# A change to a kernel

A Trainium2 kernel in raw Bass. Each change is traced through the code before it is run; then its result is given, and at the end why.

## The inputs

From the reference program:

~~~python
D_MODEL = 2048
BATCH = 1
SEQ = 256
DEPTH = 1
CHUNK = 64
HEAD_DIM = 64
A_Q_HEADS = D_MODEL // 2 // HEAD_DIM
A_KV_HEADS = A_Q_HEADS // 8
A_GROUP = A_Q_HEADS // A_KV_HEADS
A_WINDOW = 128
A_WINDOW_CHUNKS = A_WINDOW // CHUNK
B_HEADS = D_MODEL // 2 // HEAD_DIM
B_LEFT_CHUNKS = 8
B_REL_CLIP = 256
T5_BUCKETS = 32
T5_MAX_DIST = 128
D_FF = -(-8 * D_MODEL // (3 * 256)) * 256
A_QW = A_Q_HEADS * HEAD_DIM
A_KVW = A_KV_HEADS * HEAD_DIM
B_W = B_HEADS * HEAD_DIM
IN_COLS = A_QW + 2 * A_KVW + 3 * B_W + 2 * D_MODEL
EPS = 1e-6
NEG = -1e30
kernel_name = 'hybrid_swa_sink_chunk_relbias_block'
_drawn_inputs = setup_inputs
def setup_inputs(seed: int = 0) -> dict:
    key = jax.random.key(seed)
    ks = jax.random.split(key, 17)
    def nrm(k, shape, scale):
        return jax.random.normal(k, shape, jnp.float32) * scale
    return {
        'x': nrm(ks[0], (BATCH, SEQ, D_MODEL), 1.0),
        'norm_mix_g': 1.0 + nrm(ks[1], (DEPTH, D_MODEL), 0.02),
        'w_in': nrm(ks[2], (DEPTH, D_MODEL, IN_COLS), D_MODEL ** -0.5),
        'q_norm_a': 1.0 + nrm(ks[3], (DEPTH, HEAD_DIM), 0.02),
        'k_norm_a': 1.0 + nrm(ks[4], (DEPTH, HEAD_DIM), 0.02),
        'sink_a': nrm(ks[5], (DEPTH, A_Q_HEADS), 1.0),
        't5_bias': nrm(ks[6], (T5_BUCKETS, A_Q_HEADS), 0.3),
        'q_norm_b': 1.0 + nrm(ks[7], (DEPTH, HEAD_DIM), 0.02),
        'k_norm_b': 1.0 + nrm(ks[8], (DEPTH, HEAD_DIM), 0.02),
        'rel_bias_b': nrm(ks[9], (DEPTH, B_HEADS, 2 * B_REL_CLIP + 1), 0.3),
        'w_branch_a': nrm(ks[10], (DEPTH, A_QW, D_MODEL), A_QW ** -0.5),
        'w_branch_b': nrm(ks[11], (DEPTH, B_W, D_MODEL), B_W ** -0.5),
        'w_out': nrm(ks[12], (DEPTH, D_MODEL, D_MODEL), D_MODEL ** -0.5),
        'norm_ffn_g': 1.0 + nrm(ks[13], (DEPTH, D_MODEL), 0.02),
        'w_ffn_gate': nrm(ks[14], (DEPTH, D_MODEL, D_FF), D_MODEL ** -0.5),
        'w_ffn_up': nrm(ks[15], (DEPTH, D_MODEL, D_FF), D_MODEL ** -0.5),
        'w_ffn_down': nrm(ks[16], (DEPTH, D_FF, D_MODEL), D_FF ** -0.5),
    }
def setup_inputs(seed=0):
    import zlib
    import numpy as np
    out = dict(_drawn_inputs(seed))
    spreads = {}
    factors = {'norm_mix_g': 8.0,
     'q_norm_a': 8.0,
     'k_norm_a': 8.0,
     'sink_a': 8.0,
     'q_norm_b': 8.0,
     'k_norm_b': 8.0,
     'norm_ffn_g': 3.788}
    for name, (base, spread) in spreads.items():
        noise = np.random.default_rng([zlib.crc32(name.encode()), seed]).standard_normal(out[name].shape)
        drawn = base * np.exp(spread * noise) if base else spread * noise
        out[name] = __import__('jax').numpy.asarray(drawn.astype(out[name].dtype))
    for name, factor in factors.items():
        out[name] = (out[name] * factor).astype(out[name].dtype)
    return out
~~~

## The kernel

This version passes the check below. Parts that the changes do not touch are left out, as marked.

~~~python
from contextlib import ExitStack
import numpy as np
import concourse.bass as bass
from concourse import mybir
F32 = mybir.dt.float32
F32R = mybir.dt.float32r
ACT = mybir.ActivationFunctionType
ALU = mybir.AluOpType
AX = mybir.AxisListType
P = 128
COLS = 512
GROUP = COLS // P
HD = 64
PIECE_KT = 2
CHUNK_KT = 4
# ... lines 16 to 19 left out
UNIT_KT = 4
UNIT = UNIT_KT * COLS
# ... lines 22 to 29 left out
class Job:
    def __init__(self, kind, n, weight, row0, col0, cols, kts, lhs, kt0, pair):
# ... lines 32 to 34 left out
        self.weight, self.row0, self.col0, self.cols = weight, row0, col0, cols
        self.kts, self.pieces = kts, kts // PIECE_KT
        self.lhs, self.kt0 = lhs, kt0
# ... lines 38 to 44 left out
def stepped(a, b, i, deep=True):
    j = Job(a.kind, a.n + (b.n - a.n) * i, a.weight, a.row0, a.col0 + (b.col0 - a.col0) * i, a.cols, a.kts, a.lhs,
            a.kt0, a.pair)
# ... lines 48 to 52 left out
    if a.set is not None:
# ... lines 54 to 56 left out
        j.before = stepped(a.before, b.before, i, False)
    return j
def plan(d, qa, kva, qb):
# ... lines 60 to 63 left out
    def job(kind, n, weight, row0, col0, cols, kts, lhs, kt0, pair=None):
        if pair is None:
            pair = turn[0]
            turn[0] ^= 1
        jobs.append(Job(kind, n, weight, row0, col0, cols, kts, lhs, kt0, pair))
# ... lines 69 to 96 left out
        j.before = last_of.get(j.pair)
# ... lines 98 to 108 left out
class Unit:
    def __init__(self, panel, name, raw, kt0):
        self.panel, self.name, self.raw, self.kt0 = panel, name, raw, kt0
        self.index = self.hi = self.lo = 0
class Panel:
    def __init__(self, n, kind, col, kts, prev):
        self.n, self.kind, self.col, self.kts, self.prev = n, kind, col, kts, prev
        self.block = self.block_slot = self.row = self.down = 0
        self.unit, self.order = {}, []
        self.slot, self.landed = {}, {}
    def add_unit(self, name, raw, kt0):
        self.unit[name] = Unit(self, name, raw, kt0)
    def add_products(self):
# ... lines 122 to 124 left out
        rest = self.kts // UNIT_KT - 2
        for half in range(2):
            for i in range(rest):
                name = f"N{2 * half + i}"
                self.add_unit(name, name, (2 + i) * UNIT_KT)
# ... lines 130 to 140 left out
class Load:
    def __init__(self, panel, name, half, kt0):
        self.panel, self.name, self.half, self.kt0 = panel, name, half, kt0
# ... lines 144 to 147 left out
def plan_panels(kt, ff_cols, d_cols, first_index):
    last_out = Panel(-1, "out", d_cols - 1, kt, None)
    for i in range(kt // UNIT_KT):
        last_out.add_unit(f"O{i}", f"O{i}", i * UNIT_KT)
    panels = []
    def panel(kind, col, kts):
        panels.append(Panel(len(panels), kind, col, kts, panels[-1] if panels else None))
        panels[-1].add_products()
        return panels[-1]
# ... lines 157 to 167 left out
    for p in panels:
        short = p.kind == "down" and p.col == 0 and p.kts < kt
        for name in SHORT_ORDER if short else ORDER if p.n else FIRST_ORDER:
            owner = p.prev if name[-1] == "-" else last_out if name[0] == "O" else p
            if name[0:2] in owner.unit:
                p.order.append(owner.unit[name[0:2]])
        if p is panels[-1]:
            p.order += [p.unit[name] for name in ("N2", "N3") if name in p.unit]
        for u in p.order:
            u.index = index
            index += 1
    return last_out, panels
def plan_splits(units, first_out, pieces):
    hi = [first_out, pieces - 2, pieces, None]
    lo = [first_out, pieces - 2, pieces]
    for u in units:
        if u.panel.n == 1 and hi[-1] is None:
            hi[-1] = pieces
        u.hi = min((i for i in range(HI_SLOTS) if hi[i] is not None), key=lambda i: hi[i])
        u.lo = min(range(LO_SLOTS), key=lambda i: lo[i])
        u.hi_after, u.lo_after = hi[u.hi], lo[u.lo]
        hi[u.hi] = lo[u.lo] = u.index + 1
def plan_loads(units, first_free):
    loads, held, count = [], [None] * QUAD_SLOTS, [0] * QUAD_SLOTS
    needs = {"M1": ("11",), "M5": ("12",), "M6": ("22",), "M2": ("21",)}
    where = {"11": (0, 0), "12": (1, 0), "21": (0, UNIT_KT), "22": (1, UNIT_KT)}
    for u in units:
        for name in needs.get(u.name, (u.name,) if u.name[0] in "NO" else ()):
            half, kt0 = where.get(name) or (int(u.name[1]) // 2 if u.name[0] == "N" else 0, u.kt0)
            loads.append(Load(u.panel, name, half, kt0))
# ... lines 198 to 205 left out
    for load in loads:
        slot = min(range(QUAD_SLOTS), key=lambda i: first_free[i] if held[i] is None else last_use(held[i]))
        load.slot = slot
        if held[slot] is not None:
            load.freed = ("sum", held[slot].panel) if held[slot].name == "11" else ("lo", last_use(held[slot]))
        held[slot] = load
        count[slot] += 1
        load.panel.slot[load.name] = slot
        load.panel.landed[load.name] = 16 * count[slot]
    return loads
def build(nc, x, norm_mix_g, w_in, q_norm_a, k_norm_a, sink_a, t5_bias, q_norm_b, k_norm_b, rel_bias_b,
          w_branch_a, w_branch_b, w_out, norm_ffn_g, w_ffn_gate, w_ffn_up, w_ffn_down, onehot, out):
    _, S, D = x.shape
    T = S // P
    KT = D // P
    NB = D // COLS
# ... lines 222 to 224 left out
    KVH = KVA // HD
# ... lines 226 to 232 left out
    PIECES = jobs[-1].piece0 + jobs[-1].pieces
    last_out, panels = plan_panels(KT, w_ffn_gate.shape[2] // COLS, NB, PIECES)
    units = [u for panel in panels for u in panel.order]
    loads = plan_loads(units, [PIECES - 2 * RAW_SLOTS + 2 * slot + 2 for slot in range(RAW_SLOTS)] + [0, 1])
    SETS = 2 + max(j.set for j in jobs if j.set is not None)
# ... lines 238 to 242 left out
    with ExitStack() as ctx:
# ... lines 244 to 252 left out
        def sem(name):
            return ctx.enter_context(nc.semaphore(name))
# ... lines 255 to 301 left out
        part = at("part", [P, T, 2 * COLS], F32, o_gate)
# ... lines 303 to 336 left out
        bank = [ctx.enter_context(nc.psum_tensor(f"bank{i}", [P, COLS], F32)) for i in range(8)]
        S_BANK, T_BANK = 4, 6
# ... lines 339 to 342 left out
        piece_used = sem("piece_used")
# ... lines 344 to 368 left out
        xT_ready = sem("xT_ready")
        heads_ready = sem("heads_ready")
        q_ss_ready = sem("q_ss_ready")
        q_rs_ready = sem("q_rs_ready")
        heads_normed = sem("heads_normed")
        turned = sem("turned")
        qk_ready = sem("qk_ready")
        v_ready = sem("v_ready")
        scores_ready = sem("scores_ready")
        scores_read = sem("scores_read")
        top_ready = sem("top_ready")
        exp_ready = sem("exp_ready")
        prob_ready = sem("prob_ready")
        prob_turned = sem("prob_turned")
        probT_ready0 = sem("probT_ready0")
        probT_ready1 = sem("probT_ready1")
        o_summed = sem("o_summed")
        o_hi = sem("o_hi")
        o_ready = sem("o_ready")
        ga_ready = sem("ga_ready")
        ga_open = sem("ga_open")
        gb_open = sem("gb_open")
        branch_a_gated = sem("branch_a_gated")
        branch_b_gated = sem("branch_b_gated")
        merged = sem("merged")
        rows_hi = sem("rows_hi")
        mT_ready = sem("mT_ready")
        fT_ready = sem("fT_ready")
        quad_landed = [sem(f"quad_landed{i}") for i in range(QUAD_SLOTS)]
# ... lines 398 to 403 stand in the diff
        q_summed = sem("q_summed")
        m1_copied = sem("m1_copied")
        m5_copied = sem("m5_copied")
        c_seeded = sem("c_seeded")
        e_seeded = sem("e_seeded")
        x21_ready = sem("x21_ready")
        xs_summed = sem("xs_summed")
        xs_hi_ready = sem("xs_hi_ready")
        xs_ready = sem("xs_ready")
        f21_ready = sem("f21_ready")
        fs_summed = sem("fs_summed")
        fs_hi_ready = sem("fs_hi_ready")
        fs_ready = sem("fs_ready")
        h_stored = sem("h_stored")
        evacuated0 = sem("evacuated0")
        evacuated1 = sem("evacuated1")
        out_added0 = sem("out_added0")
        out_added1 = sem("out_added1")
        h_ready = sem("h_ready")
        gate_open = sem("gate_open")
        gate_ready = sem("gate_ready")
        hidden_ready = sem("hidden_ready")
        lhs = {"x": (xT_hi, xT_lo), "o": (oT_hi, oT_lo), "m": (mT_hi, mT_lo)}
        flhs = {"gu": (xT_hi, xT_lo, xs_hi, xs_lo), "down": (fT_hi, fT_lo, fs_hi, fs_lo)}
        def evacuated(j):
            return {"qk": lambda: (heads_ready, j.set + 1), "kv": lambda: (heads_ready, j.set + 1),
                    "v": lambda: (v_ready, j.n + 1), "ga": lambda: (ga_ready, j.n + 1),
                    "gb": lambda: (gb_open, T * (j.n + 1)), "ba": lambda: (branch_a_gated, T * (j.n + 1)),
                    "bb": lambda: (branch_b_gated, T * (j.n + 1)), "out": lambda: (h_ready, j.n + 1)}[j.kind]()
# ... lines 433 to 438 left out
        def columns(j):
            return bass.ds(j.n * COLS, COLS) if not isinstance(j.n, int) else slice(j.n * COLS, (j.n + 1) * COLS)
        def columns_of(n):
            return slice(n * COLS, (n + 1) * COLS)
        def downs_before(panel):
            return len([p for p in panels if p.kind == "down" and p.n < panel.n])
        def hidden_turned(panel):
            return T * panel.col - panel.block - (panel.block_slot > 0)
        def groups(n):
            return bass.ds(n * GROUP, GROUP) if not isinstance(n, int) else slice(n * GROUP, (n + 1) * GROUP)
        def tokens(t):
            return slice(t * P, (t + 1) * P)
# ... lines 451 to 467 left out
        def sums(panel, name):
            return {"P": 3 * panel.n + 1, "R": 3 * panel.n + 2, "Z": 3 * panel.n + 3}[name]
        def a_bank(panel):
            return bank[0]
        def b_bank(panel):
            return bank[1]
        def c_bank(panel):
            return bank[2 + 2 * ((panel.n + 1) % 2)]
        def e_bank(panel):
            return bank[3 + 2 * ((panel.n + 1) % 2)]
        block = ctx.enter_context(nc.Block())
        @block.sync
        def _(sp):
            x_view = x[0].rearrange("(t p) d -> p t d", p=P)
            out_view = out[0].rearrange("(t p) d -> p t d", p=P)
            def load_chunk(j, q):
                c = j.piece0 // 2 + q
                slot = c % RAW_SLOTS
                if c >= RAW_SLOTS:
                    sp.wait_ge(lo_ready, 2 * (c - RAW_SLOTS) + 2 + j.off)
                w = weights[j.weight]
                rows = slice(j.row0 + q * CHUNK_KT * P, j.row0 + (q + 1) * CHUNK_KT * P)
                src = w[0, rows, bass.ds(j.col0, j.cols)].rearrange("(k p) n -> p k n", p=P)
                dst = raw[:, slot, 0:CHUNK_KT * j.cols].rearrange("p (k n) -> p k n", n=j.cols)
                sp.dma_start(dst, src).then_inc(landed[slot], 16)
            def load_first(j, k):
                width = PIECE_KT * P
                cs = slice(k * width, (k + 1) * width)
                sp.dma_start(x_rows[:, :, cs], x_view[:, :, cs]).then_inc(x_landed[k], 16)
                src = weights[j.weight][0, cs, bass.ds(j.col0, j.cols)].rearrange("(k p) n -> p k n", p=P)
                dst = raw[:, k // 2, k % 2 * PIECE_KT * COLS:(k % 2 + 1) * PIECE_KT * COLS]
                sp.dma_start(dst.rearrange("p (k n) -> p k n", n=COLS), src).then_inc(first_landed[k], 16)
            def load_bias(i):
                b, n = i % 2, i // 2
                slot = i % BIAS_SLOTS
                if i >= BIAS_SLOTS:
                    sp.wait_ge(scores_read, i - BIAS_SLOTS + 1)
# ... lines 505 to 510 left out
                for p0, key0, keys in parts:
                    rows = bass.AP(src.tensor, src.offset + 2 * n * pitch + origin + p0 + key0,
                                   [[1, HP], [pitch, 2], [1, keys]])
                    sp.dma_start(bias[p0:p0 + HP, slot, :, key0:key0 + keys], rows).then_inc(bias_landed[slot], 16)
            def do_job(j):
                for q in range(j.pieces // 2):
                    if j.prev is None:
# ... lines 518 to 522 left out
                    if i >= 0 and i // 2 < NATT:
                        if i == 0:
                            sp.wait_ge(table_stored, 16)
                            sp.wait_ge(masks_ready, 1)
                        load_bias(i // 2)
                if j.kind == "bb" and j.first:
                    sp.wait_ge(o_ready, NATT)
                    sp.dma_start(h[:], x_view).then_inc(h_landed, 16)
            sp.dma_start(mix_rows[:], norm_mix_g[0].rearrange("(k p) -> k p", p=P)).then_inc(mix_landed, 16)
            run(sp, do_job)
            def load_quad(load):
                panel, name, slot, freed = load.panel, load.name, load.slot, load.freed
                if freed is None:
                    if slot < RAW_SLOTS:
                        sp.wait_ge(lo_ready, PIECES - 2 * RAW_SLOTS + 2 * slot + 2)
                    else:
                        sp.wait_ge(piece_used, FIRST_OUT)
                elif freed[0] == "sum":
                    sp.wait_ge(sum_ready, sums(freed[1], "Z"))
                else:
                    sp.wait_ge(lo_ready, freed[1] + 1)
                if panel.kind == "out":
                    w, row0, col0 = w_out, load.kt0 * P, panel.col * COLS
                elif panel.kind == "gu":
                    w, row0 = (w_ffn_gate, w_ffn_up)[load.half], load.kt0 * P
                    col0 = panel.col * COLS
                else:
                    w, row0 = w_ffn_down, (panel.row + load.kt0) * P
                    col0 = (2 * panel.col + load.half) * COLS
                src = w[0, row0:row0 + UNIT_KT * P, col0:col0 + COLS].rearrange("(k p) n -> p k n", p=P)
                sp.dma_start(quad[slot][:].rearrange("p (k n) -> p k n", n=COLS), src).then_inc(quad_landed[slot], 16)
            for load in loads:
                load_quad(load)
            last = panels[-1]
            cs = slice(2 * last.col * COLS, 2 * (last.col + 1) * COLS)
            last_gu = [panel for panel in panels if panel.kind == "gu"][-1]
            sp.wait_ge(piece_used, last_gu.index("M3", "M7") + 1)
            sp.wait_ge(out_added0, 16 * (last.down - last.col))
            sp.wait_ge(out_added1, 16 * (last.down - last.col))
# ... lines 562 to 573 stand in the diff
            def in_order(ins):
                steps[0] += 1
                ins.then_inc(pool_step, 1)
                pool.wait_ge(pool_step, steps[0])
            in_order(nc.gpsimd.memset(ident[:], 0.0))
            nc.gpsimd.affine_select(out=ident[:], in_=ident[:], compare_op=ALU.not_equal, fill=1.0, base=0,
                                    pattern=[[-1, P]], channel_multiplier=1).then_inc(ident_ready, 1)
            in_order(nc.gpsimd.memset(minus_half[:], -0.5))
            pool.dma_start(g_rows[0:KT, :], norm_ffn_g[0].rearrange("(k p) -> k p", p=P)).then_inc(g_landed, 16)
            for r, g in enumerate((q_norm_a, k_norm_a, q_norm_b, k_norm_b)):
                pool.dma_start(g_rows[KT + r:KT + r + 1, :],
                              bass.AP(g.tensor, g.offset, [[HD, 1], [0, 2], [1, HD]])).then_inc(g_landed, 16)
            pool.dma_start(sink[:], bass.AP(sink_a.tensor, sink_a.offset, [[0, P], [1, HA]])).then_inc(sink_landed, 16)
            pool.dma_start(t5[:], t5_bias).then_inc(t5_landed, 16)
            pool.dma_start(t5_hot[:], onehot).then_inc(t5_landed, 16)
            def rsqrt(dst, mean, sums, n, width, ready):
                in_order(nc.gpsimd.tensor_scalar(mean, sums, 1.0 / n, EPS, ALU.mult, ALU.add))
                nc.gpsimd.tensor_tensor(dst, mean, minus_half[:, 0:width], ALU.pow).then_inc(ready, 1)
            pool.wait_ge(x_ss_ready, T)
            rsqrt(x_rs[:], x_ms[:], x_ss[:], D, T, x_rs_ready)
            pool.wait_ge(table_copied, 1)
            pool.dma_start(table, table_sb[:]).then_inc(table_stored, 16)
            for j in (j for j in jobs if j.kind in ("qk", "kv")):
                width = T * (j.cols if j.kind == "qk" else KVA) // HD
                pool.wait_ge(q_ss_ready, j.set + 1)
                if j.set:
                    pool.wait_ge(heads_normed, j.set)
                rsqrt(q_rs[:, 0:width], q_ms[:, 0:width], q_ss[:, 0:width], HD, width, q_rs_ready)
            out_view = out[0].rearrange("(t p) d -> p t d", p=P)
            def store_h(n):
                cs = columns_of(n)
                pool.wait_ge(h_ready, n + 1)
                pool.dma_start(out_view[:, :, cs], h[:, :, cs]).then_inc(h_stored, 16)
            for n in range(NB - 1):
                store_h(n)
            def sum_q(panel):
                pool.wait_ge(quad_landed[panel.slot["22"]], panel.landed["22"])
                pool.wait_ge(sum_ready, sums(panel, "P"))
                pool.dma_start(quad[panel.slot["12"]][:], quad[panel.slot["22"]][:],
                               accum_op=ALU.add).then_inc(q_summed, 16)
            def add_out(panel, half):
                evacuated, added = ((evacuated0, out_added0), (evacuated1, out_added1))[half]
                cs = slice((2 * panel.col + half) * COLS, (2 * panel.col + half + 1) * COLS)
                pool.wait_ge(evacuated, T * (panel.down + 1))
                pool.dma_start(out_view[:, :, cs], evac[:], accum_op=ALU.add).then_inc(added, 16)
            for panel in panels:
# ... lines 620 to 625 left out
                if panel.prev is not None and panel.prev.kind == "down":
# ... lines 627 to 629 left out
        def _(act):
            A = nc.scalar.activation
            def split_hi(j, k):
                p = j.piece0 + k
                c = p // 2
                if j.prev is None:
# ... lines 636 to 640 left out
                w = PIECE_KT * j.cols
                A(w_hi[:, p % SPLIT_SLOTS, 0:w], raw[:, c % RAW_SLOTS, (p % 2) * w:(p % 2 + 1) * w],
                  ACT.Copy).then_inc(hi_ready, 1)
            def out_of_psum(j, dst, cols, func=ACT.Copy, scale=x_rs):
                for t in range(T):
                    ins = A(dst(t), bank[2 * j.pair + t][:, cols], func, scale=scale[:, t:t + 1])
# ... lines 647 to 658 left out
            def turned_to_hi(j, dst, at_group):
                act.wait_ge(turned, j.set + 1)
                for t in range(T):
                    A(dst[:, groups(at_group), tokens(t)], bank[T_BANK + t][:].rearrange("p (k s) -> p k s", k=GROUP),
                      ACT.Copy).then_inc(rows_hi, 1)
            def turned_to_heads(j):
# ... lines 665 to 667 left out
                for t in range(T):
                    if j.kind == "kv":
                        dst, kvs = kT_a[:, :, tokens(t)], KVH
                        scale = g_col[:, 2 * KT + 1:2 * KT + 2]
                    else:
                        dst, kvs = qT[:, groups(j.n), tokens(t)], GROUP
                        if j.n < (QA + QB) // COLS:
                            dst = dst[:, :, ::-1]
# ... lines 676 to 679 left out
                    A(dst, bank[T_BANK + t][:, 0:kvs * P].rearrange("p (k s) -> p k s", k=kvs), ACT.Copy,
                      scale=scale).then_inc(qk_ready, 1)
            def follow(j, k):
                if k == 3 and j.kind in ("qk", "kv", "v", "ga", "gb"):
                    act.wait_ge(piece_used, j.piece0 + j.pieces + j.off)
                if j.kind in ("qk", "kv") and k == 3:
# ... lines 686 to 689 left out
                    if j.kind == "qk":
                        out_of_psum(j, lambda t: side_a[:, t, :], slice(0, COLS)).then_inc(heads_ready, 1)
                    else:
                        out_of_psum(j, lambda t: v_a[:, t, :], slice(KVA, 2 * KVA))
                        out_of_psum(j, lambda t: side_a[:, t, 0:KVA], slice(0, KVA)).then_inc(heads_ready, 1)
                if j.kind in ("qk", "kv") and k == 7:
                    turned_to_heads(j)
                if j.kind == "v" and k == 3:
                    act.wait_ge(table_stored, 16)
                    out_of_psum(j, lambda t: v_b[:, t, columns(j)], slice(0, COLS)).then_inc(v_ready, 1)
                if j.kind == "ga" and k == 3:
                    act.wait_ge(x_turned, KT // PIECE_KT)
                    out_of_psum(j, lambda t: gate_a[:, t, columns(j)], slice(0, COLS)).then_inc(ga_ready, 1)
# ... lines 703 to 736 left out
            def copy_probT(i):
                act.wait_ge(prob_turned, i + 1)
                A(probT[:, i % 2, 0, :], bank[T_BANK][:, 0:3 * P], ACT.Copy).then_inc(probT_ready0, 1)
            def split_o(i):
                act.wait_ge(o_summed, i + 1)
                A(oT_hi[:, (i % 2) * PAIRS + i // 2, :], bank[T_BANK][:, 0:S], ACT.Copy).then_inc(o_hi, 1)
            act.wait_ge(ident_ready, 1)
            A(sink_gap[:, 0, :], ident[:, 0:4], ACT.Copy)
            def do_job(j):
                for k in range(j.pieces):
                    if j.prev is None:
# ... lines 748 to 751 left out
                    if j.prev is jobs[0] and k < T:
# ... lines 753 to 756 left out
                    if j.prev is not None:
# ... lines 758 to 765 left out
            def unit_hi(u):
                panel, slot = u.panel, u.panel.slot[u.raw]
                if u.name in ("M5", "M6", "M4"):
                    act.wait_ge(sum_ready, sums(panel, {"M5": "P", "M6": "R", "M4": "Z"}[u.name]))
# ... lines 770 to 774 left out
                if u.hi == HI_SLOTS - 1:
                    act.wait_ge(xT_ready, KT // PIECE_KT + NB)
                A(u_hi[u.hi][:], quad[slot][:], ACT.Copy).then_inc(hi_ready, 1)
            def gate_opened(panel, t):
# ... lines 779 to 788 left out
                A(side_a[:, t, :], (a_bank, b_bank)[t](panel)[:], ACT.Sigmoid, scale=h_rs[:, t:t + 1]).then_inc(gate_open, 1)
            def evacuate(panel, half, t):
                if t == 0:
                    if half:
# ... lines 793 to 797 left out
                if half:
# ... lines 799 to 803 left out
                which = ((a_bank, b_bank), (c_bank, e_bank))[half][t]
                A(evac[:, t, :], which(panel)[:], ACT.Copy).then_inc((evacuated0, evacuated1)[half], 1)
            def copy_m5(panel):
                act.wait_ge(piece_used, panel.unit["M5"].index + 1)
                if panel.n:
                    act.wait_ge(e_seeded, panel.n)
                A(m5, by_group(e_bank(panel)[:]), ACT.Copy).then_inc(m5_copied, 1)
            def copy_m1(panel):
                act.wait_ge(piece_used, panel.unit["M1"].index + 1)
                before = panel.prev
                if before is None:
# ... lines 815 to 819 left out
                A(b_bank(panel)[:], a_bank(panel)[:], ACT.Copy).then_inc(m1_copied, 1)
            def hidden_hi(panel):
                act.wait_ge(turned, SETS + panel.col + 1)
                if panel.block_slot == 0:
                    if panel.block:
                        act.wait_ge(fs_ready, panel.block)
                    A(f21, by_group(bank[T_BANK + 1][:]), ACT.Copy).then_inc(f21_ready, 1)
                for t in range(1 if panel.block_slot == 0 else T):
                    A(fT_hi[:, groups(panel.block_slot), tokens(t)], by_group(bank[T_BANK + t][:]),
# ... lines 829 to 837 left out
            def first_unit(u):
                panel = panels[0]
# ... lines 840 to 852 left out
            def next_unit(panel, u):
# ... lines 854 to 859 left out
                own = u.panel is panel
                if before.kind == "gu":
                    if u.name == "N2" and not own:
# ... lines 863 to 869 left out
                else:
                    if u.name == "N2" and not own:
# ... lines 872 to 877 left out
            for u in panels[0].order:
                first_unit(u)
            for panel in panels[1:]:
                for u in panel.order:
                    next_unit(panel, u)
        @block.vector
        def _(dve):
# ... lines 885 to 890 left out
            def split_lo(j, k):
                p = j.piece0 + k
                dve.wait_ge(hi_ready, p + 1 + j.off)
                w = PIECE_KT * j.cols
# ... lines 895 to 905 left out
            def scale_h(n, sets):
# ... lines 907 to 910 left out
                for t in range(T):
                    ins = V.tensor_tensor(by_group(staged[:, t, :]), by_group(bank[T_BANK + t][:]),
# ... lines 913 to 922 left out
            def turned_to_lo(dst_hi, dst_lo, at_group, sets_before, ready):
                for t in range(T):
                    dve.wait_ge(rows_hi, T * sets_before + t + 1)
                    V.tensor_tensor(dst_lo[:, groups(at_group), tokens(t)],
                                    bank[T_BANK + t][:].rearrange("p (k s) -> p k s", k=GROUP),
# ... lines 928 to 931 left out
            def add_to_h(j, ready):
                for t in range(T):
                    ins = V.tensor_tensor(h[:, t, columns(j)], bank[2 * j.pair + t][:], h[:, t, columns(j)], ALU.add)
                ins.then_inc(ready, 1)
            def follow(j, k):
                if k == 3 and j.kind in ("ba", "bb", "out"):
                    dve.wait_ge(piece_used, j.piece0 + j.pieces + j.off)
                if j.kind in ("qk", "kv"):
                    nh = NH if j.kind == "qk" else KVH
                    heads = head_view(side_a, nh)
                    if k == 3:
# ... lines 943 to 946 left out
                        V.tensor_reduce(q_ss[:, 0:T * nh], head_view(side_b, nh), AX.X, ALU.add)\
# ... lines 948 to 967 left out
                if j.kind == "bb" and k == 3:
# ... lines 969 to 974 left out
                    V.tensor_tensor(staged[:], side_a[:], side_b[:], ALU.add).then_inc(merged, 1)
                if j.kind == "bb" and k == 5:
                    turned_to_lo(mT_hi, mT_lo, j.n, j.n, mT_ready)
                if j.kind == "out":
# ... lines 979 to 983 left out
                    if k == 6:
# ... lines 985 to 988 left out
                        if j.n == 1:
# ... lines 990 to 992 left out
                            V.tensor_tensor(xs[:, 3, :], xs[:, 1, :], staged[:, 0, :], ALU.add).then_inc(xs_summed, 1)
# ... lines 994 to 996 left out
            def softmax_top(i):
# ... lines 998 to 1004 left out
                for e in range(2):
                    for t in range(T):
# ... lines 1007 to 1010 left out
                        ins = V.tensor_tensor_reduce(out=scores_of(prob[:, s], e, t), in0=scores, in1=tile, scale=1.0,
                                                     scalar=start, op0=ALU.add, op1=ALU.max,
# ... lines 1013 to 1022 left out
            def softmax_scale(i):
                s = i % 2
                dve.wait_ge(exp_ready, 5 * (i + 1))
                in_order(V.tensor_tensor(denom[:, s, :], row_sum[:, s, :], sink_exp[:, s, :], ALU.add))
# ... lines 1027 to 1032 left out
            def copy_probT(i):
                dve.wait_ge(prob_turned, i + 1)
                V.tensor_copy(probT[:, i % 2, 1, :], bank[T_BANK + 1][:, 0:3 * P]).then_inc(probT_ready1, 1)
            def split_o(i):
                dve.wait_ge(o_hi, i + 1)
                at_kt = (i % 2) * PAIRS + i // 2
                V.tensor_tensor(oT_lo[:, at_kt, :], bank[T_BANK][:, 0:S], oT_hi[:, at_kt, :].bitcast(F32),
# ... lines 1040 to 1049 left out
            def do_job(j):
                for k in range(j.pieces):
                    if j.prev is None:
                        gained_to_lo(k)
                    split_lo(j, k)
                    if j.prev is None and k == 6:
# ... lines 1056 to 1062 left out
                    if j.prev is not None:
# ... lines 1064 to 1077 left out
            def unit_lo(u):
                dve.wait_ge(hi_ready, u.index + 1)
                dve.wait_ge(piece_used, u.lo_after)
                V.tensor_tensor(u_lo[u.lo][:], quad[u.panel.slot[u.raw]][:], u_hi[u.hi][:].bitcast(F32),
                                ALU.subtract).then_inc(lo_ready, 1)
            def sum_p(panel):
                dve.wait_ge(quad_landed[panel.slot["12"]], panel.landed["12"])
                dst = quad[panel.slot["11"]][:]
                V.tensor_tensor(dst, dst, quad[panel.slot["12"]][:], ALU.add).then_inc(sum_ready, 1)
            def sum_r(panel):
                dve.wait_ge(quad_landed[panel.slot["22"]], panel.landed["22"])
                dst = quad[panel.slot["11"]][:]
                V.tensor_tensor(dst, dst, quad[panel.slot["22"]][:], ALU.add).then_inc(sum_ready, 1)
            def sum_z(panel):
                dst = quad[panel.slot["21"]][:]
                V.tensor_tensor(dst, dst, quad[panel.slot["11"]][:], ALU.add).then_inc(sum_ready, 1)
            def seed_c(panel):
                dve.wait_ge(piece_used, panel.unit["M6"].index + 1)
                two_back = panel.prev.prev if panel.prev is not None else None
                if panel.n == 1:
                    dve.wait_ge(h_ready, NB)
                if two_back is not None and two_back.kind == "down":
                    dve.wait_ge(evacuated1, T * (two_back.down + 1))
                dve.wait_ge(m5_copied, panel.n + 1)
                V.tensor_tensor(by_group(c_bank(panel)[:]), m5, by_group(b_bank(panel)[:]),
                                ALU.subtract).then_inc(c_seeded, 1)
            def seed_e(panel):
                dve.wait_ge(piece_used, panel.unit["M7"].index + 1)
                V.tensor_tensor(by_group(e_bank(panel)[:]), m5, by_group(b_bank(panel)[:]),
                                ALU.subtract).then_inc(e_seeded, 1)
            def gated(panel, t):
                dve.wait_ge(gate_open, T * panel.col + t + 1)
                V.scalar_tensor_tensor(side_a[:, t, :], (a_bank, b_bank)[t](panel)[:], h_rs[:, t:t + 1], side_a[:, t, :],
                                       ALU.mult, ALU.mult).then_inc(gate_ready, 1)
            def hidden(panel, t):
# ... lines 1113 to 1117 left out
                V.scalar_tensor_tensor(side_a[:, t, :], (c_bank, e_bank)[t](panel)[:], h_rs[:, t:t + 1],
                                       side_a[:, t, :], ALU.mult, ALU.mult).then_inc(hidden_ready, 1)
            def hidden_lo(panel):
                top = [bank[T_BANK + t][:] for t in range(T)]
# ... lines 1122 to 1128 left out
                if panel.block_slot == 1:
                    V.tensor_tensor(by_group(fs[:, 0, :]), f21, by_group(top[1]), ALU.subtract)
                    in_order(V.scalar_tensor_tensor(fs[:, 1, :], fs[:, 2, :], -1.0, top[1], ALU.mult, ALU.subtract))
                    V.tensor_tensor(fs[:, 3, :], fs[:, 1, :], top[0], ALU.add).then_inc(fs_summed, 1)
# ... lines 1133 to 1139 left out
            def add_last_to_h():
                dve.wait_ge(piece_used, last_out.unit[f"O{KT // UNIT_KT - 1}"].index + 1)
                for t in range(T):
                    cs = columns_of(NB - 1)
                    ins = V.tensor_tensor(h[:, t, cs], bank[2 + t][:], h[:, t, cs], ALU.add)
                ins.then_inc(h_ready, 1)
            def first_unit(u):
                panel = panels[0]
# ... lines 1148 to 1161 left out
                if u.name == "N0":
                    scale_h(NB - 1, SETS)
                    dve.wait_ge(h_ss_ready, T * NB)
                    V.tensor_reduce(h_sum[:], h_ss[:], AX.X, ALU.add).then_inc(h_sum_ready, 1)
# ... lines 1166 to 1170 left out
            def next_unit(panel, u):
                before = panel.prev
                gu = before.kind == "gu"
                own = u.panel is panel
                unit_lo(u)
                if u.name == "M1":
                    sum_p(panel)
                    if gu:
                        gated(before, 0)
                if u.name == "M5" and gu:
                    gated(before, 1)
                if u.name == "N3" and not own or u.name == "M5" and "N3" not in before.unit:
                    sum_r(panel)
                if u.name == "M2":
                    sum_z(panel)
                    if gu:
                        hidden(before, 0)
                if u.name == "M7":
                    if gu:
                        hidden(before, 1)
                    seed_c(panel)
                if u.name == "M3":
                    seed_e(panel)
                if gu and (u.name == "N1" or u.name == "M3" and "N1" not in panel.unit):
                    hidden_lo(before)
                if u.name == "M4" and gu and before.block_slot == 1:
                    forms_lo(before)
            for u in panels[0].order:
                first_unit(u)
# ... lines 1200 to 1217 stand in the diff
            turn = nc.tensor.transpose
            def turn_x(i):
                pe.wait_ge(x_landed[i], 16)
                if i >= 4:
                    pe.wait_ge(xT_ready, i - 3)
                for c in range(2):
                    for t in range(T):
                        col = (2 * i + c) * P
                        ins = turn(bank[4 + i % 4][:, c * S + t * P:c * S + (t + 1) * P], x_rows[:, t, col:col + P],
                                   ident[:])
                ins.then_inc(x_turned, 1)
            def spin(n):
                for _ in range(n):
                    turn(bank[7][:, 0:P], ident[:], ident[:])
            def turn_set(j):
                pe.wait_ge(*staged_for(j))
                src = h[:, :, columns(j)] if j.kind == "out" else staged
                for t in range(T):
                    for g in range(KVH if j.kind == "kv" else GROUP):
                        ins = turn(bank[T_BANK + t][:, g * P:(g + 1) * P], src[:, t, g * P:(g + 1) * P], ident[:])
                ins.then_inc(turned, 1)
            def scores(i):
                b, n = i % 2, i // 2
                if i == 0:
                    pe.wait_ge(qk_ready, T * (3 * PAIRS // GROUP + 1))
                else:
                    pe.wait_ge(scores_read, i)
                for t in (1, 0):
                    for e in range(2):
                        rows = slice(e * HD, (e + 1) * HD)
                        keys = slice(0, (t + 1) * P)
                        k = qT[rows, 2 * PAIRS + n, keys] if b else kT_a[rows, 2 * n // (HA // KVH), keys]
                        dst = bank[S_BANK + e][:, 0:2 * P] if t else bank[S_BANK + e][:, 2 * P:3 * P]
                        ins = M(dst, qT[rows, b * PAIRS + n, tokens(t)], k, start=True, stop=True)
                ins.then_inc(scores_ready, 1)
            def turn_probs(i):
# ... lines 1254 to 1256 left out
                for e in range(2):
                    for c in range(3):
                        cs = slice(c * P, (c + 1) * P)
                        ins = turn(bank[T_BANK + e][:, cs], prob[:, i % 2, e, cs], ident[:])
                ins.then_inc(prob_turned, 1)
            def values(i):
# ... lines 1263 to 1267 left out
                for e in range(2):
                    rows = slice(e * HD, (e + 1) * HD)
                    v, col = (v_b, (2 * n + e) * HD) if b else (v_a, 2 * n // (HA // KVH) * HD)
                    keys0, keys1 = v[:, 0, col:col + HD], v[:, 1, col:col + HD]
                    part = probT[:, i % 2, e, :].rearrange("p (c s) -> p c s", c=3)
                    M(bank[T_BANK][rows, 0:2 * P].rearrange("p (t s) -> p t s", t=T), keys0, part[:, ::-2, ::-1],
                      start=True, stop=False)
                    ins = M(bank[T_BANK][rows, P:2 * P], keys1, part[:, 1, ::-1], start=False, stop=True)
# ... lines 1276 to 1282 left out
            def multiply(j, k):
                p = j.piece0 + k
                hi, lo = lhs[j.lhs]
                pe.wait_ge(lo_ready, p + 1 + j.off)
                if j.prev is None:
                    pe.wait_ge(xT_ready, k + 1)
                for q in range(PIECE_KT):
# ... lines 1290 to 1292 left out
                    w = slice(q * j.cols, (q + 1) * j.cols)
                    for t in range(T):
                        sums = bank[2 * j.pair + t][:, 0:j.cols]
                        x_hi, x_lo = hi[:, j.kt0 + kt, tokens(t)], lo[:, j.kt0 + kt, tokens(t)]
                        M(sums, x_hi, w_hi[:, p % SPLIT_SLOTS, w], start=kt == 0, stop=False)
                        M(sums, x_lo, w_hi[:, p % SPLIT_SLOTS, w], start=False, stop=False)
                        ins = M(sums, x_hi, w_lo[:, p % SPLIT_SLOTS, w], start=False, stop=kt == j.kts - 1)
# ... lines 1300 to 1304 left out
            spin(SPINS[1])
            turn_x(0)
            spin(SPINS[2])
            turn_x(1)
            spin(SPINS[3])
            pe.wait_ge(g_ready, 1)
            def do_job(j):
                if j.before is not None:
                    pe.wait_ge(*evacuated(j.before))
                elif j.pair == 1:
                    pe.wait_ge(table_copied, 1)
                for k in range(j.pieces):
                    a = att_step(j, k, 0)
                    if a >= 0 and a % 2 == 0 and a // 2 < NATT:
                        scores(a // 2)
                    multiply(j, k)
                    if j.prev is None and k + 2 < j.pieces:
                        turn_x(k + 2)
                    if j.prev is None and k == 5:
                        pe.wait_ge(g_landed, 16 * 5)
                        pe.wait_ge(t5_landed, 32)
                        turn(bank[2][:, REL:REL + NG - KT], g_rows[:], ident[0:NG - KT, 0:NG - KT])
                        M(bank[2][0:HA, 0:REL], t5[:], t5_hot[:], start=True, stop=True).then_inc(table_made, 1)
                    if j.prev is not None and j.prev.set is not None:
                        if k == (4 if j.prev.kind in ("qk", "kv") else 1):
                            turn_set(j.prev)
                        if k == j.pieces - 1:
                            pe.wait_ge(*set_read(j.prev))
# ... lines 1333 to 1345 stand in the diff
                return (lambda k: hi[:, kt0 + k, tokens(t)]), (lambda k: lo[:, kt0 + k, tokens(t)])
            def own(panel, kt0, t):
                return rows_of(flhs[panel.kind][0:2], kt0, t)
            def combined(panel, f):
                hi, lo = flhs[panel.kind][2:4]
                return (lambda k: hi[:, f, k * P:(k + 1) * P]), (lambda k: lo[:, f, k * P:(k + 1) * P])
            def left_ready(panel, group):
                if panel.kind == "gu":
                    pe.wait_ge(xT_ready, KT // PIECE_KT + group + 1)
                else:
                    pe.wait_ge(fT_ready, T * (panel.row // GROUP + group + 1) - panel.block - 1)
            def turn_hidden(panel):
                pe.wait_ge(hidden_ready, T * (panel.col + 1))
                if panel.col:
                    pe.wait_ge(fT_ready, hidden_turned(panel))
                    pe.wait_ge(f21_ready, panel.block + (panel.block_slot > 0))
                else:
                    pe.wait_ge(scaled_ready, NB)
                for t in range(T):
                    for g in range(GROUP):
                        ins = turn(bank[T_BANK + t][:, g * P:(g + 1) * P], side_a[:, t, g * P:(g + 1) * P], ident[:])
                ins.then_inc(turned, 1)
            def turn_h(n):
                pe.wait_ge(h_ready, n + 1)
                pe.wait_ge(scaled_ready, n)
                for t in range(T):
                    for g in range(GROUP):
                        c0 = n * COLS + g * P
                        ins = turn(bank[T_BANK + t][:, g * P:(g + 1) * P], h[:, t, c0:c0 + P], ident[:])
                ins.then_inc(turned, 1)
            def out_unit(u):
                pe.wait_ge(lo_ready, u.index + 1)
                if u.kt0 == 0:
                    pe.wait_ge(h_ready, NB - 2)
                for t in range(T):
                    ins = product(u, bank[2 + t], *rows_of((mT_hi, mT_lo), u.kt0, t), u.kt0 == 0)
                ins.then_inc(piece_used, 1)
            def unit(u):
# ... lines 1384 to 1386 left out
                if u.name == "M1":
                    if before is None:
# ... lines 1389 to 1394 left out
                    ins = product(u, a_bank(panel), *own(panel, 0, 0), True)
                if u.name == "M5":
                    two_back = before.prev if before is not None else None
                    if panel.n == 1:
                        pe.wait_ge(h_ready, NB)
                    if two_back is not None and two_back.kind == "gu":
                        pe.wait_ge(hidden_ready, T * (two_back.col + 1))
                    elif two_back is not None:
                        pe.wait_ge(evacuated1, T * (two_back.down + 1))
                    if panel.kind == "gu":
                        pe.wait_ge(xs_ready, 1)
                    else:
                        pe.wait_ge(fs_ready, panel.block + 1)
                    ins = product(u, e_bank(panel), *combined(panel, 0), True)
                if u.name == "M6":
                    pe.wait_ge(m1_copied, panel.n + 1)
                    ins = product(u, b_bank(panel), *combined(panel, 1), False)
                if u.name == "M2":
                    left_ready(panel, 1)
                    ins = product(u, a_bank(panel), *own(panel, UNIT_KT, 0), False)
                if u.name == "M7":
                    pe.wait_ge(c_seeded, panel.n + 1)
                    ins = product(u, b_bank(panel), *combined(panel, 2), False)
                if u.name == "M3":
                    pe.wait_ge(c_seeded, panel.n + 1)
                    ins = product(u, c_bank(panel), *combined(panel, 3), False)
                if u.name == "M4":
                    pe.wait_ge(e_seeded, panel.n + 1)
                    ins = product(u, b_bank(panel), *own(panel, UNIT_KT, 1), False)
                if u.name in ("N0", "N1", "N2", "N3"):
                    left_ready(panel, u.kt0 // GROUP)
                    top, bottom = (a_bank, b_bank) if u.name in ("N0", "N1") else (c_bank, e_bank)
                    ins = product(u, top(panel), *own(panel, u.kt0, 0), False)
                    if u.index == panel.a_done:
                        ins.then_inc(a_summed, 1)
# ... lines 1430 to 1436 stand in the diff
                    out_unit(u)
                else:
                    unit(u)
                if u.name == "M1":
                    turn_h(NB - 2)
                if u.name == "M2":
                    turn_h(NB - 1)
            for panel in panels[1:]:
                for u in panel.order:
                    unit(u)
                    if u.name == "M2" and panel.prev.kind == "gu":
                        turn_hidden(panel.prev)
_INS = ["x", "norm_mix_g", "w_in", "q_norm_a", "k_norm_a", "sink_a", "t5_bias", "q_norm_b", "k_norm_b", "rel_bias_b",
        "w_branch_a", "w_branch_b", "w_out", "norm_ffn_g", "w_ffn_gate", "w_ffn_up", "w_ffn_down"]
def t5_one_hot(buckets=32, max_dist=128):
    rel = np.arange(REL) - ORIGIN
    nb = buckets // 2
    exact = nb // 2
    n = np.abs(rel)
    large = exact + (np.log(np.maximum(n, 1) / exact) / np.log(max_dist / exact) * (nb - exact)).astype(np.int32)
    bucket = (rel > 0) * nb + np.where(n < exact, n, np.minimum(large, nb - 1))
    return (np.arange(buckets)[:, None] == bucket[None, :]).astype(np.float32)
def kernel(**inputs):
    import concourse.bacc as bacc
    from concourse.bass_utils import run_bass_kernel_spmd
    nc = bacc.Bacc("TRN2", target_bir_lowering=False, num_devices=1)
    arrays, args = {}, []
    for name in _INS + ["onehot"]:
# ... lines 1465 to 1471 left out
~~~

## The check

Each version is built for the chip and then run in the instruction-level simulator with its race detector on. The run must end, and the outputs must be finite and agree with the reference within bounds. A version can fail by a data race, a semaphore race, a deadlock, NaN or inf, wrong values, a read of memory that it has not written, or a refusal by the build. The simulator fills memory that was never written with NaN and refuses most reads of bytes that still belong to an earlier tile.

## Change 1, to the kernel above

~~~diff
--- before.py
+++ after.py
@@ -398,6 +398,7 @@
         sum_ready = sem("sum_ready")
         a_summed = sem("a_summed")
         c_summed = sem("c_summed")
+        e_left_summed = sem("e_left_summed")
         part_landed = sem("part_landed")
         tail_ready = sem("tail_ready")
         out_stored = sem("out_stored")
@@ -562,12 +563,15 @@
             sp.dma_start(part[:], out_view[:, :, cs]).then_inc(part_landed, 16)
             sp.wait_ge(tail_ready, 2)
             sp.dma_start(out_view[:, :, cs][:, :, 0:COLS], part[:, :, 0:COLS]).then_inc(out_stored, 16)
-            for t in range(T):
-                sp.wait_ge(tail_ready, 3 + t)
-                sp.dma_start(out_view[:, t, cs][:, COLS:], part[:, t, COLS:]).then_inc(out_stored, 16)
+            sp.wait_ge(tail_ready, 3)
+            sp.dma_start(out_view[:, 0, cs][:, COLS:], part[:, 0, COLS:]).then_inc(out_stored, 16)
+            for q in range(2):
+                right = slice(COLS + q * COLS // 2, COLS + (q + 1) * COLS // 2)
+                sp.wait_ge(tail_ready, 4 + q)
+                sp.dma_start(out_view[:, 1, cs][:, right], part[:, 1, right]).then_inc(out_stored, 16)
             sp.wait_ge(out_added0, 16 * last.down)
             sp.wait_ge(out_added1, 16 * last.down)
-            sp.wait_ge(out_stored, 48)
+            sp.wait_ge(out_stored, 64)
         @block.gpsimd
         def _(pool):
             steps = [0]
@@ -1200,18 +1204,20 @@
             for panel in panels[1:]:
                 for u in panel.order:
                     next_unit(panel, u)
-            def add_part(half, t):
+            def add_part(half, t, col0=0, cols=COLS):
                 which = ((a_bank, b_bank), (c_bank, e_bank))[half][t]
-                dst = part[:, t, half * COLS:(half + 1) * COLS]
-                V.tensor_tensor(dst, which(panels[-1])[:], dst, ALU.add).then_inc(tail_ready, 1)
+                dst = part[:, t, half * COLS + col0:half * COLS + col0 + cols]
+                V.tensor_tensor(dst, which(panels[-1])[:, col0:col0 + cols], dst, ALU.add).then_inc(tail_ready, 1)
             dve.wait_ge(part_landed, 16)
             dve.wait_ge(piece_used, max(panels[-1].a_done, panels[-1].b_done) + 1)
             add_part(0, 0)
             add_part(0, 1)
             dve.wait_ge(c_summed, panels[-1].n + 1)
             add_part(1, 0)
+            dve.wait_ge(e_left_summed, 1)
+            add_part(1, 1, 0, COLS // 2)
             dve.wait_ge(piece_used, panels[-1].c_done + 1)
-            add_part(1, 1)
+            add_part(1, 1, COLS // 2, COLS // 2)
         @block.tensor
         def _(pe):
             M = nc.tensor.matmul
@@ -1333,13 +1339,14 @@
                     if a >= 0 and 1 <= a // 2 <= NATT:
                         (values if a % 2 else turn_probs)(a // 2 - 1)
             run(pe, do_job)
-            def product(u, dst, a_hi, a_lo, start):
+            def product(u, dst, a_hi, a_lo, start, col0=0, cols=COLS):
                 hi, lo = u_hi[u.hi], u_lo[u.lo]
+                sums = dst[:, col0:col0 + cols]
                 for k in range(UNIT_KT):
-                    w = slice(k * COLS, (k + 1) * COLS)
-                    M(dst[:], a_hi(k), hi[:, w], start=start and k == 0, stop=False, skip_group_check=True)
-                    M(dst[:], a_lo(k), hi[:, w], start=False, stop=False, skip_group_check=True)
-                    ins = M(dst[:], a_hi(k), lo[:, w], start=False, stop=k == UNIT_KT - 1, skip_group_check=True)
+                    w = slice(k * COLS + col0, k * COLS + col0 + cols)
+                    M(sums, a_hi(k), hi[:, w], start=start and k == 0, stop=False, skip_group_check=True)
+                    M(sums, a_lo(k), hi[:, w], start=False, stop=False, skip_group_check=True)
+                    ins = M(sums, a_hi(k), lo[:, w], start=False, stop=k == UNIT_KT - 1, skip_group_check=True)
                 return ins
             def rows_of(tiles, kt0, t):
                 hi, lo = tiles
@@ -1430,7 +1437,12 @@
                     if u.index == panel.c_done:
                         ins.then_inc(c_summed, 1)
                     pe.wait_ge(e_seeded, panel.n + 1)
-                    ins = product(u, bottom(panel), *own(panel, u.kt0, 1), False)
+                    if u is panels[-1].order[-1]:
+                        half = COLS // 2
+                        product(u, bottom(panel), *own(panel, u.kt0, 1), False, 0, half).then_inc(e_left_summed, 1)
+                        ins = product(u, bottom(panel), *own(panel, u.kt0, 1), False, half, half)
+                    else:
+                        ins = product(u, bottom(panel), *own(panel, u.kt0, 1), False)
                 ins.then_inc(piece_used, 1)
             for u in panels[0].order:
                 if u.name[0] == "O":
~~~

### Trace

1. The hunks, in order.
- Semaphores: one new one, `e_left_summed`.
- Sync tail: the store of `part[:, 1, COLS:]` becomes two stores of 256 columns behind `tail_ready` 4 and 5. The last wait on `out_stored` goes from 48 to 64.
- Vector tail: `add_part` takes `col0` and `cols`. The last add becomes two, the first behind `e_left_summed` and the second behind `piece_used`.
- `product`: takes a column window, applied to the PSUM destination and to the weight slice.
- Last unit on the tensor queue: `product` on the bottom bank runs twice, on columns 0:256 and then 256:512. The first run increments `e_left_summed`.

2. Is the new semaphore sound? `then_inc(e_left_summed, 1)` sits on the last matmul that `product` returns. It is reached only when `u is panels[-1].order[-1]`. That unit comes from `p.order += [p.unit[name] for name in ("N2", "N3") ...]`, so it is an N unit of the last panel and takes the branch holding the new code. The count goes from 0 to 1 once, and `dve.wait_ge(e_left_summed, 1)` needs exactly that. No second engine increments it. The allocator of other semaphores is partly left out, but one more name is small against the 256 on the core, of which some are reserved.

3. Do the counts on `tail_ready` agree? `add_part(0,0)` gives 1, `add_part(0,1)` 2, `add_part(1,0)` 3, the left half 4 and the right half 5. Sync waits 2, 3, 4, 5, and each store reads only columns added by then: `part[:, 0, 512:]` after 3, `part[:, 1, 512:768]` after 4, `part[:, 1, 768:1024]` after 5. The increments come from one engine in order, so no value can be reached by another mix.

4. Does `out_stored` reach 64? The left-half store of both token tiles gives 16, `t = 0` right gives 32, and q = 0 and q = 1 give 48 and 64. The only printed wait is for the total, so increments of DMAs in flight cannot satisfy an intermediate wait. `right` is `slice(512, 768)` then `slice(768, 1024)`, inside the 1024 columns of `cs`. The destination slices are disjoint.

5. Does the `product` window address the right weights? For `col0 = 0, cols = 256`, w is 0:256, 512:768, 1024:1280, 1536:1792. For `col0 = 256` it is 256:512, 768:1024, 1280:1536, 1792:2048. All are within the 2048 columns of a unit. The default gives the old slices. Each column receives the same 12 products in the same order. `sums` is [128, 256] fp32, half a bank, and the moving width of 256 is legal.

6. Does a changed group flag spoil the sums? Both calls pass `start=False`, so no matmul of the last unit clears bits. The bits of `e_bank` were set over all 512 columns by M5, which passes `True` there. The vector seed neither sets nor clears them, so both halves accumulate on the seed. The left half closes with `stop=True`, which clears nothing. Values close.

7. Which physical bank is split? `e_bank(panel)` is `bank[3 + 2 * ((panel.n + 1) % 2)]`, so bank 3 or 5, one whole [128, 512] fp32 tensor of 2 KiB. Both halves lie in that one bank: left bytes 0:1024, right bytes 1024:2048, on all 128 partitions and therefore in all four quadrants.

8. What does the tensor queue do after the left half? The code is `product(..., 0, half).then_inc(e_left_summed, 1)` followed directly by `ins = product(..., half, half)`. No `pe.wait_ge` stands between them. The 12 right-half matmuls write bytes 1024:2048 of the bank straight after the increment.

9. What does the vector queue do at that moment? Before it come `dve.wait_ge(c_summed, panels[-1].n + 1)` and `add_part(1, 0)`, which reads `c_bank`. `c_summed` is incremented by the top product, ahead of the 12 left-half matmuls of N = 256, about 110 ns each warm, or some 1.3 us. `add_part(1, 0)` over 512 fp32 from PSUM takes roughly 0.7 us, so Vector normally already waits at `e_left_summed`. On 1 it executes `V.tensor_tensor(dst, which(panels[-1])[:, 0:256], dst, ...)`, a read of bytes 0:1024 of the same bank.

10. Question: does the disjointness of the columns make this safe? The Trainium skill's PSUM page says it does not. A TensorE write and a VectorE read in the same bank and quadrant at once raise `PSUM_COLLISION`, disjoint columns included, and the reader mostly gets wrong data. The rule is to guard by bank and quadrant. The read lasts about 0.4 us and the right-half writes about 1.3 us, starting together. Nothing orders them.

11. Was this ordering present before? The removed form had `dve.wait_ge(piece_used, panels[-1].c_done + 1)` before the only read of the bank, after every write to it. The second new add still has that wait, but the first lost it. Elsewhere the printed kernel keeps to whole banks: M6 waits `m1_copied`, M7 waits `c_seeded`, M4 waits `e_seeded`, and the out-panel adds wait on `piece_used`. The split read is the one place where Vector reads a bank that TensorE is still writing.

12. `add_part(1, 0)` against the bottom product: the top bank is 2 or 4 and the bottom 3 or 5, different banks. If the last unit is also `c_done`, `c_summed` comes after its top product, so that read closes. The aliasing of `part` over `o_gate` is unchanged.

13. Weighing: counts, addresses, accumulation bits and stores close. No cycle of waits appears, since PE waits for nothing new. The remaining fault is the unordered Vector read of the left half beside TensorE writes to the right half of one bank, met on practically every schedule because the increment releases Vector just as TensorE goes straight on to the right half. The uncertainty is only whether the detector judges by bank or by bytes. The forecast is a PSUM bank conflict, reported as a data race.

Verdict before the run: it fails with a data race (chance of passing: 15 in 100).

### Result

The version failed with a data race.

~~~text
PsumBankConflict: PSUM bank conflict (core 0): DVE READ(bank5) and the earlier PE WRITE(bank5) both use PSUM bank 5, partitions 0-31, and nothing orders them: the earlier instruction is PE instruction #5867 and engine DVE is only synchronized with PE instructions through #5855.
Prior Instruction I-10758 :  PE Matmult out=[dt.float32@bank5_set+256:[[512, 128], [1, 256]]] in=[dt.float32r@u_lo0_63_set+1792:[[2048, 128], [1, 256]], dt.float32r@fT_hi_76_set+2944:[[4096, 128], [1, 128]]] start_tensor_calc=False stop_tensor_calc=True tile_size=(128, 128) tile_position=(0, 0)  update:S[piece_used]++1
Current Instruction I-4426 : DVE TensorTensor wait:S[e_left_summed]>=1 out=[dt.float32@part_93_set+1536:[[2048, 128], [1, 256]]] in=[dt.float32@bank5_set:[[512, 128], [1, 256]], dt.float32@part_93_set+1536:[[2048, 128], [1, 256]]] op=AluOpType.add  update:S[tail_ready]++1
~~~

## Trying a fix

Steps 7 to 11 found this: I-4426 reads `bank5` columns 0:256 after `e_left_summed`, which orders PE only through #5855, while #5867 ends the right half at `bank5_set+256`. The right-half product needs another bank; the previous panel's `e_bank` is free once `evacuated1` says so.

~~~diff
--- before.py
+++ after.py
@@ -568,5 +568,5 @@
             for q in range(2):
                 right = slice(COLS + q * COLS // 2, COLS + (q + 1) * COLS // 2)
-                sp.wait_ge(tail_ready, 4 + q)
+                sp.wait_ge(tail_ready, 4 + 2 * q)
                 sp.dma_start(out_view[:, 1, cs][:, right], part[:, 1, right]).then_inc(out_stored, 16)
             sp.wait_ge(out_added0, 16 * last.down)
@@ -1217,6 +1217,9 @@
             dve.wait_ge(e_left_summed, 1)
             add_part(1, 1, 0, COLS // 2)
+            add_part(1, 1, COLS // 2, COLS // 2)
+            dve.wait_ge(tail_ready, 5)
             dve.wait_ge(piece_used, panels[-1].c_done + 1)
-            add_part(1, 1, COLS // 2, COLS // 2)
+            dst = part[:, 1, COLS + COLS // 2:2 * COLS]
+            V.tensor_tensor(dst, e_bank(panels[-1].prev)[:, COLS // 2:COLS], dst, ALU.add).then_inc(tail_ready, 1)
         @block.tensor
         def _(pe):
@@ -1441,5 +1444,6 @@
                         half = COLS // 2
                         product(u, bottom(panel), *own(panel, u.kt0, 1), False, 0, half).then_inc(e_left_summed, 1)
-                        ins = product(u, bottom(panel), *own(panel, u.kt0, 1), False, half, half)
+                        pe.wait_ge(evacuated1, T * (panel.prev.down + 1))
+                        ins = product(u, e_bank(panel.prev), *own(panel, u.kt0, 1), True, half, half)
                     else:
                         ins = product(u, bottom(panel), *own(panel, u.kt0, 1), False)
~~~

PE writes bank 3 while Vector reads bank 5, so the two no longer meet. `start=True` opens fresh sums, and Vector adds both banks' right columns, with `tail_ready` 5 ordering the repeated use of `part`; the last store waits for 6. The main risk is the new `evacuated1` wait, whose increments rest on partly left-out Scalar lines. They likely precede the last unit and need nothing from it. Changed rounding should be negligible. Chance of passing: 88 in 100.

The patched version passed the check.

The pass confirms that the check finds no unordered pair once the right half goes to the previous panel's `e_bank`, and that the sums stay within bounds. The patch was not run on a chip. It cures the fault and keeps the early left add and store. It gives up the single right-half add: Vector now adds two banks there. That `evacuated1` reaches its count in time was partly a guess at left-out lines; the run bears it out.

## Why change 1 failed

The deciding rule, from the Trainium skill's PSUM page, is order by bank and quadrant, not by columns. Before the change, the only read of the finished sums in that bank waited for `piece_used` at `c_done + 1`, after all their writes. On a chip, TensorE writes against VectorE reads at disjoint columns were measured as a collision with mostly wrong read data, so harm comes wherever the accesses overlap. The run shows missing order, not overlap.

The trace in hindsight. The forecast was right, by the right cause. Step 10 decided it, resting on steps 7 to 9. The result settles step 13's doubt: the detector judges by bank, since it reports a read of 256 columns from offset 0 against a write of 256 from offset 256. It also bears out step 7's choice of banks and the weight slice start 1792 in step 5. One phrase is false: step 11 calls the removed add's read "the only read of the bank", but `copy_m5` on Scalar also reads `e_bank(panel)`, before the seed is written; the verdict does not change. Step 9's 110 ns comes from the skill's isolated bf16 matmul gap, while these operands are float32r, so its times, and "practically every schedule" in step 13, are estimates, not run. Step 11's claim that this is "the one place where Vector reads a bank that TensorE is still writing" rests partly on left-out lines.

To carry over. When a PSUM accumulation is split by columns so that evacuation can start early, check whether the next matmuls write the same bank and quadrants; a semaphore on the finished columns does not order the read against them.
